# A change to a kernel

A Trainium2 kernel in raw Bass. Each change is traced through the code before it is run; then its result is given, and at the end why.

## The inputs

From the reference program:

~~~python
D_MODEL = 1024
BATCH = 1
SEQ = 128
DEPTH = 2
DEC_BATCH = 1
DEC_SEQ = 128
PAST_LEN = 128
GRID_W = 64
EPS = 1e-6
ROPE_BASE = 10000.0
QBLOCK = 128
H_A = 4
DH_A = 64
DV_A = 2 * DH_A
W_A = H_A * DV_A
C_B = 512
SHORT_K = 3
H_EMB = 33
H_FFN = 64
H_FAST_DECAY = 0.3
H_SLOW_DECAY = 1.5
H_TARGET = 1e-2
H_C = 4
DK_C = 64
DV_C = 128
W_C = H_C * DV_C
CHUNK = 128
N_EXPERTS = 16
N_GROUPS = 4
EXP_PER_GROUP = N_EXPERTS // N_GROUPS
TOP_K = 2
D_FF = 512
SPLIT_SIZES = (H_A * 2 * DH_A, H_A * 2 * DH_A, W_A, 3 * C_B, H_C * DK_C, H_C * DK_C, W_C, W_C)
D_IN = 2 * H_A * 2 * DH_A + W_A + 3 * C_B + 2 * H_C * DK_C + 2 * W_C
kernel_name = 'hybrid_diffattn_hyena_retnet_groupmoe_prefix'
~~~

The reference program's inputs, by name, type and shape:

~~~text
x_prompt: float32 [1, 128, 1024]
x_sample: float32 [1, 128, 1024]
cache_attn_k: float32 [1, 2, 128, 4, 128]
cache_attn_v: float32 [1, 2, 128, 4, 128]
state_retention: float32 [1, 2, 2, 4, 64, 128]
c: float32 [1, 1024]
c_ctx: float32 [1024]
w_ada: float32 [2, 1024, 6144]
b_ada: float32 [2, 6144]
norm1_g: float32 [2, 1024]
norm2_g: float32 [2, 1024]
final_g: float32 [1024]
w_in: float32 [2, 1024, 4608]
attn_lambda: float32 [2, 4, 64]
attn_subln_g: float32 [2, 128]
hy_conv_w: float32 [2, 3, 1536]
hy_conv_b: float32 [2, 1536]
hy_f_w1: float32 [2, 33, 64]
hy_f_b1: float32 [2, 64]
hy_f_w2: float32 [2, 64, 64]
hy_f_b2: float32 [2, 64]
hy_f_w3: float32 [2, 64, 1024]
hy_skip: float32 [2, 512]
ret_decay_exp: float32 [2, 2, 4]
w_branch_a: float32 [2, 512, 1024]
w_branch_b: float32 [2, 512, 1024]
w_branch_c: float32 [2, 512, 1024]
w_gate: float32 [2, 1024, 3072]
b_gate: float32 [2, 3072]
w_out: float32 [2, 1024, 1024]
w_router: float32 [1024, 16]
b_router: float32 [16]
moe_w1: float32 [2, 16, 1024, 512]
moe_w3: float32 [2, 16, 1024, 512]
moe_w2: float32 [2, 16, 512, 1024]
~~~

## The kernel

This version passes the check below. Parts that the changes do not touch are left out, as marked.

~~~python
import math
from contextlib import ExitStack
import numpy as np
import concourse.bass as bass
from concourse import mybir
F32 = mybir.dt.float32
ALU = mybir.AluOpType
ACT = mybir.ActivationFunctionType
AX = mybir.AxisListType
P = 128
D = 1024
DEPTH = 2
SEQ = 128
GROUPS = 2
TOK = GROUPS * SEQ
KT = D // P
EPS = 1e-6
GRID_W = 64
ROPE_BASE = 10000.0
H_A, DH_A, DV_A = 4, 64, 128
C_B = 512
SHORT_K = 3
H_EMB, H_FFN = 33, 64
# ... lines 24 to 29 stand in the diff
ROUND = 12582912.0
SIN_EDGE = 3.1415925
PIECE = 2048
SLOTS = 8
W_IN_ORDER = [1536 + 256 * i for i in range(6)] + [3072, 3328, 3584, 3840, 0, 256, 512, 768,
                                                   1024, 1280, 4096, 4352]
# ... lines 36 to 42 stand in the diff
    at, out = 0, {}
    for name, n in parts:
# ... lines 45 to 56 left out
SHD, N_SHD = columns(("final", 8), ("router", 128), ("b_router", 16), ("cond", 16))
def constant_columns():
# ... lines 59 to 72 left out
    row, col = (i // GRID_W).astype(np.float32), (i % GRID_W).astype(np.float32)
# ... lines 74 to 101 left out
    one = np.ones((P, 1))
    put("xf", one * (i + 1)[None])
    put("xb", one * (SEQ - i)[None])
    d = i[None, :] - i[:, None]
    put("df", np.maximum(d, 0))
    put("db", np.maximum(-d, 0))
    put("mf", d >= 0)
    put("mb", d <= 0)
# ... lines 110 to 121 stand in the diff
        s_probs_ready = sem("probs_ready")
        s_amixT_ready = sem("amixT_ready")
# ... lines 124 to 129 left out
        s_bank_free = [sem(f"bank_free{b}") for b in range(8)]
# ... lines 131 to 135 left out
        s_decay_exp = sem("decay_exp")
        s_decay_ln = sem("decay_ln")
# ... lines 138 to 151 stand in the diff
        s_hid = [sem(f"hid{n}") for n in range(3)]
        s_hid_arg = sem("hid_arg")
# ... lines 154 to 191 left out
        s_stores_read = sem("stores_read")
# ... lines 193 to 199 left out
        s_vector_link = sem("vector_link")
        s_vr_copied = sem("vr_copied")
        s_weights_in = [sem(f"weights_in{slot}") for slot in range(SLOTS)]
        s_weights_used = sem("weights_used")
        s_x_in = sem("x_in")
# ... lines 205 to 216 left out
        def sb(name, *shape):
            return ctx.enter_context(nc.sbuf_tensor(name, list(shape), F32))
        ring = sb("ring", P, SLOTS, PIECE)
        cst = sb("cst", P, N_CST)
        shd = sb("shd", P, N_SHD)
        par = sb("par", P, N_PAR)
        x = sb("x", P, KT, TOK)
        h = sb("h", P, KT, TOK)
# ... lines 225 to 234 stand in the diff
        filt = sb("filt", P, 3, C_B)
        zt = sb("zt", P, C_B)
        ysp = sb("ysp", P, 2, C_B)
        tmp = sb("tmp", P, C_B)
        attr = sb("attr", P, H_C, SEQ)
        qx = sb("qx", P, 2, 2, SEQ)
# ... lines 241 to 248 left out
        rmsi = sb("rmsi", P, TOK)
        ones = sb("ones", P, P)
        zeros = sb("zeros", P, P)
        modT = sb("modT", P, 48, 2)
        amp = sb("amp", P, 2, 8, 2)
        condT = sb("condT", P, 8, 32)
# ... lines 255 to 261 stand in the diff
            sm[:, 0:12], sm[:, 16:28], sm[:, 32:44], sm[:, 48:56], sm[:, 64:68], sm[:, 72:96],
            sm[:, 100:101], sm[:, 104:105])
# ... lines 264 to 267 left out
        arg = sm[:, 432:560]
        red = sm[:, 560:592]
# ... lines 270 to 278 stand in the diff
        def R(name, rows=P):
            return par[0:rows, PAR[name][0]:PAR[name][1]]
        def H(name):
            return shd[:, SHD[name][0]:SHD[name][1]]
        ident = C("ident")
# ... lines 284 to 287 left out
        def g_cols(g):
            return slice(g * SEQ, (g + 1) * SEQ)
# ... lines 290 to 305 stand in the diff
            pool.dma_start(shd[:, :], shared).then_inc(s_shared_in, 16)
            pool.memset(condT[:, :, :], 0.0).then_inc(s_cond_zero, 1)
            pool.memset(ones[:, :], 1.0).then_inc(s_ones_set, 1)
            pool.memset(zeros[:, :], 0.0).then_inc(s_zeros_set, 1)
            for layer in range(DEPTH):
                if layer:
                    pool.wait_ge(s_params_used, layer - 1 + 1)
                pool.dma_start(par[:, :], params[layer, :, :]).then_inc(s_params_in, 16)
                if layer == 0:
                    pool.dma_start(x[:, :, :], x_in).then_inc(s_x_in, 16)
                pool.dma_start(kc[:, :, :], k_cache[layer]).then_inc(s_cache_in, 16)
                pool.dma_start(vc[:, :], v_cache[layer]).then_inc(s_cache_in, 16)
                pool.dma_start(sc[:, :, :, :], s_cache[layer]).then_inc(s_cache_in, 16)
                pool.wait_ge(s_qa_copied, 4 * layer + 4)
                pool.dma_start(k_out[layer], qk[:, 4:8, 0:SEQ]).then_inc(s_stored, 16)
# ... lines 321 to 323 left out
                for way in range(2):
# ... lines 325 to 330 stand in the diff
        @block.tensor
        def _(pe):
            held = [0] * 8
            pieces = [0]
            def take(b):
                if held[b]:
                    pe.wait_ge(s_bank_free[b], held[b])
                held[b] += 1
            def piece(width):
                n = pieces[0]
                pieces[0] += 1
                pe.wait_ge(s_weights_in[n % SLOTS], 16 * (n // SLOTS + 1))
                return ring[:, n % SLOTS, :].rearrange("p (k n) -> p k n", n=width)
            def then(bank_, event):
                pe.matmul(bank_[0:32, 510:512], zeros[:, 0:32], zeros[:, 0:2], start=False, stop=False,
                          skip_group_check=True).then_inc(event, 1)
            def ada(layer, q):
                w = [piece(256) for _ in range(4)]
                take(q % 2)
                for k in range(KT):
                    for j in range(4):
                        last = pe.matmul(bank[q % 2][32 * j:32 * j + 32, 0:256], condT[:, k, :],
                                         w[j][:, k, :], start=(k == 0), stop=(k == KT - 1),
                                         skip_group_check=True)
                last.then_inc(s_weights_used, 4)
                pe.matmul(bank[q % 2][0:32, 510:512], zeros[:, 0:32], zeros[:, 0:2], start=True,
                          stop=True, skip_group_check=True).then_inc(s_mod_rows, 1)
# ... lines 358 to 364 left out
            def filter_step(layer, n):
# ... lines 366 to 376 left out
                elif n == 2:
                    pe.wait_ge(s_hid[2], layer + 1)
                    for c in range(2):
                        take(4 + c)
                        w3 = R("f_w3", 64)[:, c * 512:(c + 1) * 512]
# ... lines 382 to 523 left out
            def att_out(layer, i):
# ... lines 525 to 529 left out
                cols = slice(hh * P, (hh + 1) * P)
# ... lines 531 to 538 left out
            def merge(layer):
                u = U_MERGE
                for half in range(2):
                    for branch, src, event in ((1, uc, s_yb_ready), (2, gr, s_yc_ready),
# ... lines 543 to 557 left out
                        last.then_inc(s_weights_used, 1)
                        then(bank[b], s_proj_done)
            def out_proj(layer):
                for u in range(U_OUT, N_PROJ):
# ... lines 562 to 571 left out
                    last.then_inc(s_weights_used, 1)
                    then(bank[b], s_proj_done)
            def route(layer):
                take(5)
                for g in range(GROUPS):
                    for k in range(KT):
                        if g == 0:
                            pe.wait_ge(s_h_ready_v, KT * (2 * layer + 1) + k + 1)
                            pe.wait_ge(s_h_ready_s, KT * (2 * layer + 1) + k + 1)
                        last = pe.matmul(bank[5][:, g * 16:(g + 1) * 16], h[:, k, g_cols(g)],
# ... lines 582 to 628 stand in the diff
            for layer in range(DEPTH):
                for q in range(6):
# ... lines 631 to 680 left out
                        o_norm(layer, 3)
                merge(layer)
# ... lines 683 to 698 stand in the diff
            sc_e = act_e
            links = [0]
            def link(ins):
                links[0] += 1
                ins.then_inc(s_scalar_link, 1)
                sc_e.wait_ge(s_scalar_link, links[0])
            def squares(count, source, per):
                for half in range(2):
                    if source is s_x_in:
                        sc_e.wait_ge(s_x_in, 16)
                    else:
                        sc_e.wait_ge(source, per + 2 * half + 2)
                    sc_e.activation(h[:, 4 * half:4 * half + 4, :], x[:, 4 * half:4 * half + 4, :],
                                    ACT.Square).then_inc(s_x_squared, 1)
            def norm(count, which):
                sc_e.wait_ge(s_norm_mean, count + 1)
# ... lines 715 to 717 left out
                for k in range(KT):
                    sc_e.wait_ge(s_h_scaled, KT * count + k + 1)
                    sc_e.activation(h[:, k, 0:SEQ], h[:, k, 0:SEQ], ACT.Identity,
                                    scale=amp[:, which, k, 0:1],
                                    bias=modT[:, 24 * which + k, 0:1]).then_inc(s_h_ready_s, 1)
            def o_rms(layer, j):
# ... lines 724 to 728 left out
                sc_e.activation(tmp[:, :], rinv[:, :], ACT.Sqrt).then_inc(s_o_root, 1)
# ... lines 730 to 732 left out
            sc_e.activation(condT[:, :, 0:2], cond, ACT.Tanh, scale=0.5).then_inc(s_cond_tanh, 1)
            for layer in range(DEPTH):
                sc_e.wait_ge(s_consts_in, 16)
                sc_e.wait_ge(s_params_in, 16 * (layer + 1))
                sc_e.activation(lgs[:, :], par[:, PAR["rde"][0]:PAR["rde_q"][1]], ACT.Exp,
                                scale=-math.log(2.0)).then_inc(s_decay_exp, 1)
# ... lines 739 to 743 left out
                for t in range(2):
                    for way, name in enumerate(("xf", "xb")):
                        sc_e.activation(xi[:, t, way, :], C(name), ACT.Exp,
                                        scale=lgm[:, 8 + 2 * t + way:9 + 2 * t + way])
# ... lines 748 to 828 left out
                def softmax(i):
# ... lines 830 to 834 left out
                    for c in range(2):
                        sc_e.activation(probs[:, i % 2, c, 0:n], bank[4 + c][:, 0:n], ACT.Exp,
                                        scale=DH_A ** -0.5, bias=mx[:, 2 + c:3 + c],
# ... lines 838 to 851 left out
                def state_copy():
                    for way in range(2):
                        sc_e.wait_ge(s_state_sum, 2 * layer + way + 1)
                        sc_e.activation(sout[:, way, :], bank[4 + way][0:64, :], ACT.Copy).then_inc(
                            s_state_copied, 1)
                        sc_e.wait_ge(s_state_copied, 2 * layer + way + 1)
                        sc_e.sem_inc(s_bank_free[4 + way], 1)
# ... lines 859 to 868 left out
                for u in (16, 17):
                    _, src, _ = unit(u)
                    t = 2 * (u - U_GR)
                    sc_e.activation(gr[:, t:t + 2, :], src, ACT.Tanh, scale=0.5).then_inc(
# ... lines 873 to 887 left out
                squares(2 * layer + 1, s_x_mixed, 4 * layer)
# ... lines 889 to 900 stand in the diff
        def _(dve):
            links = [0]
            def link(ins):
                links[0] += 1
                ins.then_inc(s_vector_link, 1)
                dve.wait_ge(s_vector_link, links[0])
            def tt(out, a, b, op):
                return dve.tensor_tensor(out, a, b, op)
            def ts(out, a, s1, op0, s2=None, op1=None):
                if op1 is None:
                    return dve.tensor_scalar(out, a, s1, None, op0)
                return dve.tensor_scalar(out, a, s1, s2, op0, op1)
            def stt(out, a, s, b, op0, op1):
                return dve.scalar_tensor_tensor(out, a, s, b, op0, op1)
            def norm(count, which):
                dve.wait_ge(s_norm_sum, count + 1)
                link(ts(rmsi[:, :], bank[4][:, 0:TOK], 1.0 / D, ALU.mult, EPS, ALU.add))
                dve.sem_inc(s_bank_free[4], 1)
                dve.sem_inc(s_norm_mean, 1)
                dve.wait_ge(s_norm_root, count + 1)
                link(dve.reciprocal(rmsi[:, :], rms[:, :]))
                for k in range(KT):
                    tt(h[:, k, :], x[:, k, :], rmsi[:, :], ALU.mult).then_inc(s_h_scaled, 1)
                    dve.wait_ge(s_h_scaled, KT * count + k + 1)
                    if which is None:
                        link(ts(h[:, k, :], h[:, k, :], H("final")[:, k:k + 1], ALU.mult))
                    else:
                        ts(h[:, k, SEQ:TOK], h[:, k, SEQ:TOK], amp[:, which, k, 1:2], ALU.mult,
                           modT[:, 24 * which + k, 1:2], ALU.add).then_inc(s_h_ready_v, 1)
            def sine_arg(layer, n):
# ... lines 931 to 933 left out
                dve.sem_inc(s_bank_free[4], 1)
# ... lines 935 to 944 left out
            for layer in range(DEPTH):
# ... lines 946 to 1153 left out
                for u in range(U_OUT, N_PROJ):
                    src, free = unit(u)
# ... lines 1156 to 1168 left out
                e_, sel_, tmp_, oh1, oh2 = (rt[:, n, :, :] for n in range(5))
                link(dve.tensor_reduce(red[:, 0:2], lg3, AX.X, ALU.max))
                link(tt(e_, lg3, per_token(red[:, 0:2]), ALU.subtract))
                dve.sem_inc(s_bank_free[5], 1)
# ... lines 1173 to 1196 left out
                link(ts(red[:, 8:16], red[:, 16:24], -1.0, ALU.add, BIG, ALU.mult))
                gm4 = red[:, 16:24].unsqueeze(2).broadcast_to([P, 8, 4])
                gb4 = red[:, 8:16].unsqueeze(2).broadcast_to([P, 8, 4])
                link(tt(s4, s4, gm4, ALU.mult))
                link(tt(s4, s4, gb4, ALU.add))
# ... lines 1202 to 1236 stand in the diff
                        t = 2 * b + c
                        for g in range(GROUPS):
                            link(stt(x[:, t, g_cols(g)], src[:, c, g_cols(g)],
                                     modT[:, 40 + t, g:g + 1], x[:, t, g_cols(g)], ALU.mult, ALU.add))
                    dve.sem_inc(s_bank_free[b], 1)
# ... lines 1242 to 1244 left out
def lay_out(a):
    def blocks(w, c0, width):
        k = w.shape[0] // P
        return w[:, c0:c0 + width].reshape(k, P, width).transpose(1, 0, 2).reshape(P, k * width)
    pieces = []
    for l in range(DEPTH):
        pieces += [blocks(a["w_ada"][l], c, 256) for c in range(0, 6 * D, 256)]
        pieces += [blocks(a["w_in"][l], c, 256) for c in W_IN_ORDER]
        pieces += [blocks(a["w_gate"][l], c, 256) for c in range(0, 3 * D, 256)]
# ... lines 1254 to 1268 stand in the diff
    for l in range(DEPTH):
        def put(name, v):
            params[l, :v.shape[0], PAR[name][0]:PAR[name][1]] = v
# ... lines 1272 to 1288 left out
    shared = np.zeros((P, N_SHD), np.float32)
# ... lines 1290 to 1293 left out
    x = np.concatenate([a["x_prompt"][0], a["x_sample"][0]], 0)
    x_in = x.T.reshape(KT, P, TOK).transpose(1, 0, 2)
    k_cache = a["cache_attn_k"][0].transpose(0, 3, 2, 1)
    v_cache = a["cache_attn_v"][0].reshape(DEPTH, SEQ, H_A * DV_A)
    s = a["state_retention"][0]
    s_cache = np.zeros((DEPTH, P, H_C, 2, DV_C), np.float32)
# ... lines 1300 to 1306 stand in the diff
         ("s_out", (DEPTH, 2, DK_C, H_C * DV_C))]
def kernel(**inputs):
# ... lines 1309 to 1311 left out
    data = lay_out({n: np.asarray(v) for n, v in inputs.items()})
# ... lines 1313 to 1316 left out
    for name, shape in _OUTS:
        args.append(nc.dram_tensor(name, shape, F32, kind="ExternalOutput").ap())
# ... lines 1319 to 1325 left out
~~~

## The check

Each version is built for the chip and then run in the instruction-level simulator with its race detector on. The run must end, and the outputs must be finite and agree with the reference within bounds. A version can fail by a data race, a semaphore race, a deadlock, NaN or inf, wrong values, a read of memory that it has not written, or a refusal by the build. The simulator fills memory that was never written with NaN and refuses most reads of bytes that still belong to an earlier tile.

## Change 1, to the kernel above

~~~diff
--- before.py
+++ after.py
@@ -24,6 +24,10 @@
 H_C, DK_C, DV_C = 4, 64, 128
 N_EXPERTS, N_GROUPS, EPG = 16, 4, 4
 D_FF = 512
+PAIRS = N_EXPERTS // 2
+BLOCK = 64
+MORE = 2 * TOK // (BLOCK + 1)
+OVER = (TOK - 1) // BLOCK
 BIG = 1.0e30
 TWO_PI_HI = 6.28125
 TWO_PI_LO = 2.0 * math.pi - 6.28125
@@ -36,7 +40,8 @@
 U_HY, U_QR, U_KR, U_VR, U_QA, U_KA, U_VA, U_GR, U_GATE, U_MERGE, U_OUT = (
     0, 6, 7, 8, 10, 12, 14, 16, 18, 30, 42)
 N_PROJ = 46
-ADA_PIECES = 24
+DENSE_PIECES = 64
+PIECES = DENSE_PIECES + 6 * N_EXPERTS
 def lam_init(layer):
     return 0.8 - 0.6 * math.exp(-0.3 * layer)
 def columns(*parts):
@@ -110,12 +115,44 @@
     put("zf", (SEQ - 1 - i)[:, None])
     put("zb", i[:, None])
     return c.astype(np.float32)
-def trunk_program(nc, weights, params, consts, shared, x_in, k_cache, v_cache, s_cache,
+def trunk_program(nc, weights, experts, params, consts, shared, x_in, k_cache, v_cache, s_cache,
                   y_out, k_out, v_out, s_out):
     with ExitStack() as ctx:
         def sem(name):
             return ctx.enter_context(nc.semaphore(name))
         s_act_ready = sem("act_ready")
+        s_more_in = [sem(f"more_in{n}") for n in range(2)]
+        s_chosen = sem("chosen")
+        s_ranked = sem("ranked")
+        s_tokens_turned = sem("tokens_turned")
+        s_tokens_copied = sem("tokens_copied")
+        s_tokens_copied_s = sem("tokens_copied_s")
+        s_picks = sem("picks")
+        s_scat_sum = sem("scat_sum")
+        s_scat_ready = sem("scat_ready")
+        s_gathered = sem("gathered")
+        s_hgat_lo = sem("hgat_lo")
+        s_hgat_hi = sem("hgat_hi")
+        s_act_turned = sem("act_turned")
+        s_actT_ready = sem("actT_ready")
+        s_y_sum = sem("y_sum")
+        s_y_lo = sem("y_lo")
+        s_y_hi = sem("y_hi")
+        s_combined = sem("combined")
+        s_experts_done = sem("experts_done")
+        s_more_known = sem("more_known")
+        s_more_picked = sem("more_picked")
+        s_more_used = sem("more_used")
+        s_more_gathered = sem("more_gathered")
+        s_more_hgat = sem("more_hgat")
+        s_more_ff = sem("more_ff")
+        s_more_tanh = sem("more_tanh")
+        s_more_act = sem("more_act")
+        s_more_turned = sem("more_turned")
+        s_more_actT = sem("more_actT")
+        s_more_ysum = sem("more_ysum")
+        s_more_y = sem("more_y")
+        s_more_combined = sem("more_combined")
         s_mod_rows = sem("mod_rows")
         s_mod_rows_copied = sem("mod_rows_copied")
         s_cond_zero = sem("cond_zero")
@@ -138,14 +175,9 @@
         s_decay_log = sem("decay_log")
         s_decay_one = sem("decay_one")
         s_dft_done = sem("dft_done")
-        s_expert_done = sem("expert_done")
         s_ff_sum = sem("ff_sum")
         s_ff_tanh = sem("ff_tanh")
-        s_gate_ready = sem("gate_ready")
-        s_gate_wide = sem("gate_wide")
-        s_gates_turned = sem("gates_turned")
         s_gr_tanh = sem("gr_tanh")
-        s_gt_ready = sem("gt_ready")
         s_h_ready_s = sem("h_ready_s")
         s_h_ready_v = sem("h_ready_v")
         s_h_scaled = sem("h_scaled")
@@ -225,10 +257,11 @@
         gates = sb("gates", P, 24, TOK)
         uc = sb("uc", P, 12, TOK)
         qk = sb("qk", P, 8, TOK)
-        qkr = sb("qkr", P, 4, TOK)
+        mix = sb("mix", P, 8, TOK)
+        qkr = mix[:, 0:4, :]
         va = sb("va", P, GROUPS, 512)
         vr = sb("vr", P, GROUPS, 512)
-        gr = sb("gr", P, 4, TOK)
+        gr = mix[:, 4:8, :]
         kc = sb("kc", P, H_A, SEQ)
         vc = sb("vc", P, H_A * DV_A)
         sc = sb("sc", P, H_C, 2, DV_C)
@@ -255,7 +288,8 @@
         sm = sb("sm", P, 640)
         kz = probs[:, 0, :, :]
         sout = qkr[0:64, :, :].rearrange("p a b -> p (a b)").rearrange("p (a b) -> p a b", a=2)
-        gt = sb("gt", N_EXPERTS, TOK)
+        ints = ctx.enter_context(nc.sbuf_tensor("ints", [P, 2], mybir.dt.int32))
+        cnt = sb("cnt", P, 3, OVER * N_EXPERTS)
         rt = sb("rt", P, 6, 2, N_EXPERTS)
         pair = sb("pair", P, 8, 6)
         lgs, lgu, lgm, zeta, lamv, b_half, subg, neglam = (
@@ -270,9 +304,19 @@
         hs = uc[:, 0:4, :].rearrange("p a b -> p (a b)").rearrange("p (a b) -> p a b", a=2)
         habs = uc[:, 4:8, :].rearrange("p a b -> p (a b)").rearrange("p (a b) -> p a b", a=2)
         merged = uc[:, 4:12, :]
-        th = gates[:, 0:2, :]
-        sact = gates[:, 2:4, :]
-        act = gates[:, 4:12, :]
+        def flat(a):
+            return a.rearrange("p a b -> p (a b)")
+        htok = flat(gates[:, 0:8, :]).rearrange("p (g n) -> p g n", g=2)
+        hgat = flat(gates[:, 8:12, :]).rearrange("p (k s) -> p k s", k=KT)
+        th = flat(gates[:, 12:14, :])
+        act = flat(gates[:, 14:16, :])
+        actT = [flat(gates[:, 16 + 2 * i:18 + 2 * i, :]).rearrange("p (f s) -> p f s", f=4)
+                for i in range(2)]
+        scat = [gates[:, 20 + i, :] for i in range(3)]
+        ysb = flat(uc[:, 0:4, :])
+        pick = [uc[:, 4 + i, :].rearrange("p (g s) -> p g s", g=2) for i in range(2)]
+        pickg = [uc[:, 6 + i, :].rearrange("p (g s) -> p g s", g=2) for i in range(2)]
+        more = [flat(qk[:, :, :]), flat(mix[:, :, :])]
         bank = [ctx.enter_context(nc.psum_tensor(f"bank{b}", [P, 512], F32)) for b in range(8)]
         def C(name, rows=P):
             return cst[0:rows, CST[name][0]:CST[name][1]]
@@ -290,16 +334,27 @@
         block = ctx.enter_context(nc.Block())
         @block.sync
         def _(sp):
-            def load(slot, n):
-                sp.dma_start(ring[:, slot, :], weights[n, :, :]).then_inc(s_weights_in[slot], 16)
-            for slot in range(SLOTS):
-                load(slot, slot)
-            laps = weights.rearrange("(l s) p c -> l s p c", s=SLOTS)
-            with sp.Fori(1, laps.shape[0]) as lap:
-                for slot in range(SLOTS):
-                    sp.wait_ge(s_weights_used, lap * SLOTS + (slot + 1 - SLOTS))
-                    sp.dma_start(ring[:, slot, :], laps[bass.ds(lap, 1), slot, :, :].rearrange(
-                        "a p c -> (a p) c")).then_inc(s_weights_in[slot], 16)
+            laps = weights.rearrange("d (l s) p c -> d l s p c", s=SLOTS)
+            for layer in range(DEPTH):
+                base = layer * PIECES
+                if layer == 0:
+                    for slot in range(SLOTS):
+                        sp.dma_start(ring[:, slot, :], weights[0, slot, :, :]).then_inc(
+                            s_weights_in[slot], 16)
+                with sp.Fori(0 if layer else 1, laps.shape[1]) as lap:
+                    for slot in range(SLOTS):
+                        sp.wait_ge(s_weights_used, lap * SLOTS + (base + slot + 1 - SLOTS))
+                        sp.dma_start(ring[:, slot, :], laps[layer, bass.ds(lap, 1), slot, :, :].rearrange(
+                            "a p c -> (a p) c")).then_inc(s_weights_in[slot], 16)
+                n = base + DENSE_PIECES
+                for p in range(PAIRS + 1):
+                    todo = [(2 * p + c % 2, c // 2) for c in range(8)] if p < PAIRS else []
+                    todo += [(2 * p - 2 + c % 2, 4 + c // 2) for c in range(4)] if p else []
+                    for e, part in todo:
+                        sp.wait_ge(s_weights_used, n - SLOTS + 1)
+                        sp.dma_start(ring[:, n % SLOTS, :], experts[layer, e, part]).then_inc(
+                            s_weights_in[n % SLOTS], 16)
+                        n += 1
         @block.gpsimd
         def _(pool):
             pool.dma_start(cst[:, :], consts).then_inc(s_consts_in, 16)
@@ -325,6 +380,22 @@
                     pool.dma_start(s_out[layer, way], sout[:, way, :]).then_inc(s_stored, 16)
                 pool.wait_ge(s_stored, 16 * 4 * (layer + 1))
                 pool.sem_inc(s_stores_read, 1)
+                pool.wait_ge(s_more_known, layer + 1)
+                blocks = pool.value_load(ints[0:1, 0:1], min_val=0, max_val=MORE)
+                for i in range(MORE):
+                    with pool.If(blocks > i):
+                        pool.wait_ge(s_more_picked, MORE * layer + i + 1)
+                        e = pool.value_load(ints[0:1, 1:2], min_val=0, max_val=N_EXPERTS - 1)
+                        for part in range(6):
+                            n = 6 * (MORE * layer + i) + part
+                            if n >= 2:
+                                pool.wait_ge(s_more_used, n - 1)
+                            pool.dma_start(more[part % 2], experts[layer, bass.ds(e, 1), part, :, :]
+                                           .rearrange("a p c -> (a p) c")).then_inc(
+                                               s_more_in[part % 2], 16)
+                    with pool.Else():
+                        for part in range(2):
+                            pool.sem_inc(s_more_in[part], 48)
             pool.wait_ge(s_y_ready, 1)
             pool.dma_start(y_out, h[:, :, :]).then_inc(s_stored, 16)
             pool.wait_ge(s_stored, 16 * (4 * DEPTH + 1))
@@ -582,47 +653,125 @@
                                          H("router")[:, k * 16:(k + 1) * 16], start=(k == 0),
                                          stop=(k == KT - 1))
                 last.then_inc(s_logits, 1)
-            def gates_turn(layer):
-                pe.wait_ge(s_gate_ready, layer + 1)
+            def ranks(layer):
+                pe.wait_ge(s_chosen, layer + 1)
                 take(5)
+                for col, parts in ((0, (("mf", 0),)), (1, (("mf", 1), (None, 0))),
+                                   (2, ((None, 0), (None, 1)))):
+                    for n, (m, g) in enumerate(parts):
+                        last = pe.matmul(bank[5][:, 16 * col:16 * col + 16],
+                                         C(m) if m else ones[:, :], rt[:, 3, g, :],
+                                         start=(n == 0), stop=(n == len(parts) - 1))
+                last.then_inc(s_ranked, 1)
+            def tokens_turn(layer):
+                for n in range(4):
+                    b = (4, 6, 7, 4)[n]
+                    take(b)
+                    for c in range(4):
+                        k = 4 * (n % 2) + c
+                        last = pe.transpose(bank[b][:, c * P:(c + 1) * P], h[:, k, g_cols(n // 2)],
+                                            ident)
+                    last.then_inc(s_tokens_turned, 1)
+            def gather(layer, p):
+                pe.wait_ge(s_picks, PAIRS * layer + p + 1)
+                take(4)
                 for g in range(GROUPS):
-                    last = pe.transpose(bank[5][0:16, g_cols(g)], rt[:, 5, g, :], ident)
-                last.then_inc(s_gates_turned, 1)
-            def moe_in(layer, e):
-                if e == 0:
-                    pe.wait_ge(s_gt_ready, layer + 1)
-                take(7)
-                pe.matmul(bank[7][:, 0:TOK], ident[0:N_EXPERTS, e:e + 1].broadcast_to([N_EXPERTS, P]), gt[:, :], start=True, stop=True).then_inc(
-                    s_gate_wide, 1)
+                    last = pe.transpose(bank[4][:, g_cols(g)], pickg[p % 2][:, g, :], ident)
+                last.then_inc(s_scat_sum, 1)
+                for half in (1, 0):
+                    take(4 + half)
+                    for c in range(4):
+                        k = 4 * half + c
+                        for g in range(GROUPS):
+                            if p == 0 and c == 0:
+                                pe.wait_ge(s_tokens_copied, 4 * (layer + 1))
+                            last = pe.matmul(bank[4 + half][:, c * P:(c + 1) * P],
+                                             htok[:, g, k * P:(k + 1) * P], pick[p % 2][:, g, :],
+                                             start=(g == 0), stop=(g == 1))
+                    last.then_inc(s_gathered, 1)
+            def moe_in(layer, p):
+                pe.wait_ge(s_hgat_lo, PAIRS * layer + p + 1)
+                pe.wait_ge(s_hgat_hi, PAIRS * layer + p + 1)
                 for half in range(2):
-                    w1, w3 = piece(256), piece(256)
-                    for c in range(2):
-                        n = 4 * e + 2 * half + c
-                        b = 4 + n % 3
-                        take(b)
-                        for j, w in enumerate((w1, w3)):
-                            for k in range(KT):
-                                last = pe.matmul(bank[b][:, j * TOK:(j + 1) * TOK],
-                                                 w[:, k, c * P:(c + 1) * P], h[:, k, :],
-                                                 start=(k == 0), stop=(k == KT - 1))
-                        if c == 0:
-                            last.then_inc(s_ff_sum, 1)
+                    for b in (6, 7):
+                        if half == 0:
+                            take(b)
+                        w = piece(256), piece(256)
+                        for k in range(KT):
+                            for j in range(2):
+                                last = pe.matmul(bank[b][64 * j:64 * j + 64, half * 256:half * 256 + 256],
+                                                 hgat[:, k, 64 * j:64 * j + 64], w[j][:, k, :],
+                                                 start=(k == 0), stop=(k == KT - 1),
+                                                 skip_group_check=True)
+                        last.then_inc(s_weights_used, 2)
+                then(bank[7], s_ff_sum)
+            def act_turn(layer, p):
+                pe.wait_ge(s_act_ready, PAIRS * layer + p + 1)
+                take(6)
+                for f in range(4):
+                    last = pe.transpose(bank[6][:, f * P:(f + 1) * P], act[:, f * P:(f + 1) * P], ident)
+                last.then_inc(s_act_turned, 1)
+            def moe_out(layer, p):
+                pe.wait_ge(s_actT_ready, PAIRS * layer + p + 1)
+                for half in range(2):
+                    w = piece(512), piece(512)
+                    take(4 + half)
+                    for f in range(4):
+                        for j in range(2):
+                            last = pe.matmul(bank[4 + half][64 * j:64 * j + 64, :],
+                                             actT[p % 2][:, f, 64 * j:64 * j + 64], w[j][:, f, :],
+                                             start=(f == 0), stop=(f == 3), skip_group_check=True)
                     last.then_inc(s_weights_used, 2)
-                    then(bank[b], s_ff_sum)
-            def moe_out(layer, e):
-                for half in range(2):
-                    w = piece(512)
-                    for d in range(4):
-                        dt = 4 * half + d
-                        for f in range(4):
-                            if half == 0 and d == 0:
-                                pe.wait_ge(s_act_ready, 64 * layer + 4 * e + f + 1)
-                            last = pe.matmul(bank[dt // 2][:, (dt % 2) * TOK:(dt % 2 + 1) * TOK],
-                                             w[:, f, d * P:(d + 1) * P],
-                                             act[:, 4 * (e % 2) + f, :], start=False, stop=False,
-                                             skip_group_check=True)
-                    last.then_inc(s_weights_used, 1)
-                then(bank[0], s_expert_done)
+                    then(bank[4 + half], s_y_sum)
+                combine(s_y_lo, s_y_hi, PAIRS * layer + p + 1, s_scat_ready, scat[p % 3])
+                then(bank[0], s_combined)
+            def combine(lo, hi, count, scat_event, matrix):
+                pe.wait_ge(scat_event, count)
+                for dt in range(KT):
+                    if dt == 0:
+                        pe.wait_ge(lo, count)
+                    if dt == 4:
+                        pe.wait_ge(hi, count)
+                    pe.matmul(bank[dt // 2][:, (dt % 2) * TOK:(dt % 2 + 1) * TOK],
+                              ysb[:, dt * P:(dt + 1) * P], matrix, start=False, stop=False,
+                              skip_group_check=True)
+            def more_block(layer, i):
+                n = MORE * layer + i
+                def loaded(part):
+                    pe.wait_ge(s_more_in[part % 2], 16 * (3 * n + part // 2 + 1))
+                    return more[part % 2]
+                pe.wait_ge(s_more_picked, n + 1)
+                for g in range(GROUPS):
+                    pe.transpose(bank[6][:, g_cols(g)], pickg[0][:, g, :], ident)
+                for k in range(KT):
+                    for g in range(GROUPS):
+                        pe.matmul(bank[4 + k // 4][:, (k % 4) * P:(k % 4 + 1) * P],
+                                  htok[:, g, k * P:(k + 1) * P], pick[0][:, g, :],
+                                  start=(g == 0), stop=(g == 1))
+                then(bank[5], s_more_gathered)
+                pe.wait_ge(s_more_hgat, n + 1)
+                for part in range(4):
+                    w = loaded(part).rearrange("p (k n) -> p k n", n=256)
+                    cols = slice(256 * (part // 2), 256 * (part // 2) + 256)
+                    for k in range(KT):
+                        last = pe.matmul(bank[6 + part % 2][:, cols], hgat[:, k, :], w[:, k, :],
+                                         start=(k == 0), stop=(k == KT - 1))
+                    last.then_inc(s_more_used, 1)
+                then(bank[7], s_more_ff)
+                pe.wait_ge(s_more_act, n + 1)
+                for f in range(4):
+                    last = pe.transpose(bank[4][:, f * P:(f + 1) * P], act[:, f * P:(f + 1) * P], ident)
+                last.then_inc(s_more_turned, 1)
+                pe.wait_ge(s_more_actT, n + 1)
+                for part in range(4, 6):
+                    w = loaded(part).rearrange("p (f n) -> p f n", n=512)
+                    for f in range(4):
+                        last = pe.matmul(bank[2 + part][:, :], actT[0][:, f, :], w[:, f, :],
+                                         start=(f == 0), stop=(f == 3))
+                    last.then_inc(s_more_used, 1)
+                then(bank[7], s_more_ysum)
+                combine(s_more_y, s_more_y, n + 1, s_more_y, scat[0])
+                then(bank[0], s_more_combined)
             pe.wait_ge(s_cond_ready, 1)
             pe.wait_ge(s_ones_set, 1)
             pe.wait_ge(s_zeros_set, 1)
@@ -683,16 +832,34 @@
                 out_proj(layer)
                 norm_sum(2 * layer + 1)
                 route(layer)
-                gates_turn(layer)
+                tokens_turn(layer)
+                ranks(layer)
                 for b in range(4):
                     take(b)
                     pe.matmul(bank[b][:, :], zeros[:, :], h[:, 0:2, :], start=True, stop=False,
                               skip_group_check=True)
-                for e in range(N_EXPERTS):
-                    moe_in(layer, e)
-                    if e:
-                        moe_out(layer, e - 1)
-                moe_out(layer, N_EXPERTS - 1)
+                gather(layer, 0)
+                for p in range(PAIRS):
+                    moe_in(layer, p)
+                    if p + 1 < PAIRS:
+                        gather(layer, p + 1)
+                    act_turn(layer, p)
+                    if p:
+                        moe_out(layer, p - 1)
+                moe_out(layer, PAIRS - 1)
+                for b in range(4, 8):
+                    take(b)
+                pe.wait_ge(s_more_known, layer + 1)
+                blocks = pe.value_load(ints[0:1, 0:1], min_val=0, max_val=MORE)
+                for i in range(MORE):
+                    with pe.If(blocks > i):
+                        more_block(layer, i)
+                    with pe.Else():
+                        for event in (s_more_gathered, s_more_ff, s_more_turned, s_more_ysum,
+                                      s_more_combined):
+                            pe.sem_inc(event, 1)
+                        pe.sem_inc(s_more_used, 6)
+                then(bank[0], s_experts_done)
             norm_sum(2 * DEPTH)
         @block.scalar
         def _(act_e):
@@ -889,12 +1056,57 @@
                 norm(2 * layer + 1, 1)
                 sc_e.wait_ge(s_logits_shifted, layer + 1)
                 sc_e.activation(rt[:, 0, :, :], rt[:, 0, :, :], ACT.Exp).then_inc(s_logits_exp, 1)
-                for n in range(4 * N_EXPERTS):
-                    sc_e.wait_ge(s_ff_sum, 64 * layer + n + 1)
-                    if 64 * layer + n - 1 > 0:
-                        sc_e.wait_ge(s_act_ready, 64 * layer + n - 1)
-                    sc_e.activation(th[:, n % 2, :], bank[4 + n % 3][:, 0:TOK], ACT.Tanh,
-                                    scale=0.5).then_inc(s_ff_tanh, 1)
+                for n in (1, 3):
+                    sc_e.wait_ge(s_tokens_turned, 4 * layer + n + 1)
+                    b = (4, 6, 7, 4)[n]
+                    sc_e.activation(htok[:, n // 2, 512:1024], bank[b][:, :], ACT.Copy).then_inc(
+                        s_tokens_copied_s, 1)
+                    sc_e.wait_ge(s_tokens_copied_s, 2 * layer + (n + 1) // 2)
+                    sc_e.sem_inc(s_bank_free[b], 1)
+                    sc_e.sem_inc(s_tokens_copied, 1)
+                def gathered(p):
+                    n = PAIRS * layer + p
+                    sc_e.wait_ge(s_scat_sum, n + 1)
+                    sc_e.activation(scat[p % 3], bank[4][:, 0:TOK], ACT.Copy).then_inc(s_scat_ready, 1)
+                    sc_e.wait_ge(s_scat_ready, n + 1)
+                    sc_e.sem_inc(s_bank_free[4], 1)
+                    sc_e.wait_ge(s_gathered, 2 * n + 2)
+                    sc_e.activation(flat(hgat[:, 0:4, :]), bank[4][:, :], ACT.Copy).then_inc(
+                        s_hgat_lo, 1)
+                    sc_e.wait_ge(s_hgat_lo, n + 1)
+                    sc_e.sem_inc(s_bank_free[4], 1)
+                def out_low(p):
+                    n = PAIRS * layer + p
+                    sc_e.wait_ge(s_y_sum, 2 * n + 1)
+                    if n:
+                        sc_e.wait_ge(s_combined, n)
+                    sc_e.activation(ysb[:, 0:512], bank[4][:, :], ACT.Copy).then_inc(s_y_lo, 1)
+                    sc_e.wait_ge(s_y_lo, n + 1)
+                    sc_e.sem_inc(s_bank_free[4], 1)
+                gathered(0)
+                for p in range(PAIRS):
+                    n = PAIRS * layer + p
+                    sc_e.wait_ge(s_ff_sum, n + 1)
+                    sc_e.activation(th, bank[6][:, :], ACT.Tanh, scale=0.5).then_inc(s_ff_tanh, 1)
+                    if p + 1 < PAIRS:
+                        gathered(p + 1)
+                    sc_e.wait_ge(s_act_turned, n + 1)
+                    sc_e.activation(flat(actT[p % 2]), bank[6][:, :], ACT.Copy).then_inc(
+                        s_actT_ready, 1)
+                    sc_e.wait_ge(s_actT_ready, n + 1)
+                    sc_e.sem_inc(s_bank_free[6], 1)
+                    if p:
+                        out_low(p - 1)
+                out_low(PAIRS - 1)
+                sc_e.wait_ge(s_more_known, layer + 1)
+                blocks = sc_e.value_load(ints[0:1, 0:1], min_val=0, max_val=MORE)
+                for i in range(MORE):
+                    with sc_e.If(blocks > i):
+                        sc_e.wait_ge(s_more_ff, MORE * layer + i + 1)
+                        sc_e.activation(th, bank[6][:, :], ACT.Tanh, scale=0.5).then_inc(
+                            s_more_tanh, 1)
+                    with sc_e.Else():
+                        sc_e.sem_inc(s_more_tanh, 1)
             squares(2 * DEPTH, s_x_moe, 4 * (DEPTH - 1))
             norm(2 * DEPTH, None)
         @block.vector
@@ -1202,35 +1414,143 @@
                 first_max(oh1, sel_, N_EXPERTS, falling[:, 0:16])
                 link(stt(sel_, oh1, -4.0 * BIG, sel_, ALU.mult, ALU.add))
                 first_max(oh2, sel_, N_EXPERTS, falling[:, 0:16])
-                link(tt(oh1, oh1, oh2, ALU.add))
+                tt(oh1, oh1, oh2, ALU.add).then_inc(s_chosen, 1)
+                dve.wait_ge(s_chosen, layer + 1)
+                for n in (0, 2):
+                    dve.wait_ge(s_tokens_turned, 4 * layer + n + 1)
+                    b = (4, 6, 7, 4)[n]
+                    link(dve.tensor_copy(htok[:, n // 2, 0:512], bank[b][:, :]))
+                    dve.sem_inc(s_bank_free[b], 1)
+                    dve.sem_inc(s_tokens_copied, 1)
                 link(tt(tmp_, oh1, e_, ALU.mult))
                 link(dve.tensor_reduce(red[:, 2:4], tmp_, AX.X, ALU.add))
                 link(dve.reciprocal(red[:, 4:6], red[:, 2:4]))
                 link(tt(tmp_, tmp_, per_token(red[:, 4:6]), ALU.mult))
-                ts(rt[:, 5, :, :], tmp_, 0.5, ALU.mult).then_inc(s_gate_ready, 1)
-                dve.wait_ge(s_gates_turned, layer + 1)
-                link(dve.tensor_copy(gt[:, :], bank[5][0:16, 0:TOK]))
+                gate, rank = rt[:, 5, :, :], rt[:, 4, :, :]
+                link(ts(gate, tmp_, 0.5, ALU.mult))
+                dve.wait_ge(s_ranked, layer + 1)
+                link(tt(rank, bank[5][:, 0:32].rearrange("p (a b) -> p a b", a=2), oh1, ALU.mult))
+                count = cnt[:, 2, 0:N_EXPERTS]
+                link(dve.tensor_copy(count, bank[5][:, 32:48]))
                 dve.sem_inc(s_bank_free[5], 1)
-                dve.sem_inc(s_gt_ready, 1)
-                for e in range(N_EXPERTS):
-                    for f in range(4):
-                        n = 4 * e + f
-                        b = 4 + n % 3
-                        dve.wait_ge(s_ff_tanh, 64 * layer + n + 1)
-                        if N_EXPERTS * layer + e - 1 > 0:
-                            dve.wait_ge(s_expert_done, N_EXPERTS * layer + e - 1)
-                        link(stt(sact[:, n % 2, :], th[:, n % 2, :], 1.0, bank[b][:, 0:TOK], ALU.add,
-                                 ALU.mult))
-                        link(tt(sact[:, n % 2, :], sact[:, n % 2, :], bank[b][:, TOK:2 * TOK],
-                                ALU.mult))
-                        dve.sem_inc(s_bank_free[b], 1)
-                        if f == 0:
-                            dve.wait_ge(s_gate_wide, N_EXPERTS * layer + e + 1)
-                        link(tt(act[:, 4 * (e % 2) + f, :], sact[:, n % 2, :], bank[7][:, 0:TOK],
-                                ALU.mult))
-                        dve.sem_inc(s_act_ready, 1)
+                slots = C("xf")[:, 0:BLOCK]
+                def picks(p):
+                    n = PAIRS * layer + p
+                    if p >= 2:
+                        dve.wait_ge(s_gathered, 2 * (n - 1))
+                    for g in range(GROUPS):
+                        for j in range(2):
+                            e, c = 2 * p + j, slice(64 * j, 64 * j + 64)
+                            ts(pick[p % 2][:, g, c], slots, rank[:, g, e:e + 1], ALU.is_equal)
+                            last = ts(pickg[p % 2][:, g, c], slots, rank[:, g, e:e + 1], ALU.is_equal,
+                                      gate[:, g, e:e + 1], ALU.mult)
+                    last.then_inc(s_picks, 1)
+                    dve.wait_ge(s_picks, n + 1)
+                def gathered(p):
+                    n = PAIRS * layer + p
+                    dve.wait_ge(s_gathered, 2 * n + 1)
+                    dve.tensor_copy(flat(hgat[:, 4:8, :]), bank[5][:, :]).then_inc(s_hgat_hi, 1)
+                    dve.wait_ge(s_hgat_hi, n + 1)
+                    dve.sem_inc(s_bank_free[5], 1)
+                def out_high(p):
+                    n = PAIRS * layer + p
+                    dve.wait_ge(s_y_sum, 2 * n + 2)
+                    if n:
+                        dve.wait_ge(s_combined, n)
+                    dve.tensor_copy(ysb[:, 512:1024], bank[5][:, :]).then_inc(s_y_hi, 1)
+                    dve.wait_ge(s_y_hi, n + 1)
+                    dve.sem_inc(s_bank_free[5], 1)
+                picks(0)
+                flags, upto, other = (cnt[:, n, :] for n in range(3))
+                for c in (2, 1, 0):
+                    link(ts(flags[:, 16 * c:16 * c + 16], count, BLOCK * (c + 1.0), ALU.is_gt))
+                src, dst = flags, upto
+                step = 1
+                while step < OVER * N_EXPERTS:
+                    link(dve.tensor_copy(dst[:, 0:step], src[:, 0:step]))
+                    link(tt(dst[:, step:], src[:, step:], src[:, :OVER * N_EXPERTS - step], ALU.add))
+                    src, dst = dst, (other if dst is upto else upto)
+                    step *= 2
+                upto = src
+                dve.tensor_copy(ints[:, 0:1], upto[:, OVER * N_EXPERTS - 1:]).then_inc(s_more_known, 1)
+                gathered(0)
+                for p in range(PAIRS):
+                    n = PAIRS * layer + p
+                    if p + 1 < PAIRS:
+                        picks(p + 1)
+                    dve.wait_ge(s_ff_tanh, n + 1)
+                    if n:
+                        dve.wait_ge(s_act_turned, n)
+                    link(stt(act, th, 1.0, bank[6][:, :], ALU.add, ALU.mult))
+                    dve.sem_inc(s_bank_free[6], 1)
+                    tt(act, act, bank[7][:, :], ALU.mult).then_inc(s_act_ready, 1)
+                    dve.wait_ge(s_act_ready, n + 1)
                     dve.sem_inc(s_bank_free[7], 1)
-                dve.wait_ge(s_expert_done, N_EXPERTS * (layer + 1))
+                    if p + 1 < PAIRS:
+                        gathered(p + 1)
+                    if p:
+                        out_high(p - 1)
+                out_high(PAIRS - 1)
+                def more_block(i):
+                    n = MORE * layer + i
+                    if i:
+                        dve.wait_ge(s_more_combined, n)
+                    one = tmp[:, 0:48]
+                    link(stt(one, upto, i + 1.0, flags, ALU.is_equal, ALU.mult))
+                    byexp = tmp[:, 64:80]
+                    link(tt(byexp, one[:, 0:16], one[:, 16:32], ALU.add))
+                    link(tt(byexp, byexp, one[:, 32:48], ALU.add))
+                    link(tt(tmp[:, 96:112], byexp, C("xf")[:, 0:16], ALU.mult))
+                    link(dve.tensor_reduce(red[:, 0:1], tmp[:, 96:112], AX.X, ALU.add))
+                    link(ts(ints[:, 1:2], red[:, 0:1], -1.0, ALU.add))
+                    link(ts(tmp[:, 112:128], one[:, 16:32], 2.0, ALU.mult))
+                    link(tt(tmp[:, 112:128], tmp[:, 112:128], one[:, 0:16], ALU.add))
+                    link(stt(tmp[:, 112:128], one[:, 32:48], 3.0, tmp[:, 112:128], ALU.mult, ALU.add))
+                    link(dve.tensor_reduce(red[:, 1:2], tmp[:, 112:128], AX.X, ALU.add))
+                    link(ts(red[:, 1:2], red[:, 1:2], -float(BLOCK), ALU.mult))
+                    wide_ = tmp[:, 128:160].rearrange("p (a b) -> p a b", a=2)
+                    both = byexp.unsqueeze(1).broadcast_to([P, 2, 16])
+                    link(tt(wide_, rank, both, ALU.mult))
+                    link(dve.tensor_reduce(red[:, 2:4], wide_, AX.X, ALU.add))
+                    link(ts(red[:, 2:4], red[:, 2:4], red[:, 1:2], ALU.add))
+                    link(tt(wide_, gate, both, ALU.mult))
+                    link(dve.tensor_reduce(red[:, 4:6], wide_, AX.X, ALU.add))
+                    link(dve.memset(pick[0], 0.0))
+                    link(dve.memset(pickg[0], 0.0))
+                    for g in range(GROUPS):
+                        link(ts(pick[0][:, g, 0:64], slots, red[:, 2 + g:3 + g], ALU.is_equal))
+                        link(ts(pickg[0][:, g, 0:64], slots, red[:, 2 + g:3 + g], ALU.is_equal,
+                                red[:, 4 + g:5 + g], ALU.mult))
+                    dve.sem_inc(s_more_picked, 1)
+                    dve.wait_ge(s_more_gathered, n + 1)
+                    link(dve.tensor_copy(scat[0], bank[6][:, 0:TOK]))
+                    link(dve.tensor_copy(flat(hgat[:, 0:4, :]), bank[4][:, :]))
+                    link(dve.tensor_copy(flat(hgat[:, 4:8, :]), bank[5][:, :]))
+                    dve.sem_inc(s_more_hgat, 1)
+                    dve.wait_ge(s_more_tanh, n + 1)
+                    link(stt(act, th, 1.0, bank[6][:, :], ALU.add, ALU.mult))
+                    link(tt(act, act, bank[7][:, :], ALU.mult))
+                    dve.sem_inc(s_more_act, 1)
+                    dve.wait_ge(s_more_turned, n + 1)
+                    link(dve.tensor_copy(flat(actT[0]), bank[4][:, :]))
+                    dve.sem_inc(s_more_actT, 1)
+                    dve.wait_ge(s_more_ysum, n + 1)
+                    link(dve.tensor_copy(ysb[:, 0:512], bank[6][:, :]))
+                    link(dve.tensor_copy(ysb[:, 512:1024], bank[7][:, :]))
+                    dve.sem_inc(s_more_y, 1)
+                blocks = dve.value_load(ints[0:1, 0:1], min_val=0, max_val=MORE)
+                dve.wait_ge(s_combined, PAIRS * (layer + 1))
+                for i in range(MORE):
+                    before = links[0]
+                    with dve.If(blocks > i):
+                        more_block(i)
+                    with dve.Else():
+                        for event in (s_more_picked, s_more_hgat, s_more_act, s_more_actT, s_more_y):
+                            dve.sem_inc(event, 1)
+                        dve.sem_inc(s_vector_link, links[0] - before)
+                dve.wait_ge(s_experts_done, layer + 1)
+                for b in range(4, 8):
+                    dve.sem_inc(s_bank_free[b], 1)
                 for b in range(4):
                     src = tiles(b)
                     for c in range(2):
@@ -1254,15 +1574,12 @@
         for half in range(2):
             pieces += [blocks(a[n][l], 512 * half, 512) for n in ("w_branch_b", "w_branch_c", "w_branch_a")]
         pieces += [blocks(a["w_out"][l], c, 256) for c in range(0, D, 256)]
-        def second(e):
-            return [blocks(a["moe_w2"][l, e], c, 512) for c in (0, 512)]
-        for e in range(N_EXPERTS):
-            for c in (0, 256):
-                pieces += [blocks(a["moe_w1"][l, e], c, 256), blocks(a["moe_w3"][l, e], c, 256)]
-            if e:
-                pieces += second(e - 1)
-        pieces += second(N_EXPERTS - 1)
-    weights = np.stack(pieces)
+    weights = np.stack(pieces).reshape(DEPTH, DENSE_PIECES, P, PIECE)
+    experts = np.stack([np.stack([
+        np.stack([blocks(a["moe_w1"][l, e], 0, 256), blocks(a["moe_w3"][l, e], 0, 256),
+                  blocks(a["moe_w1"][l, e], 256, 256), blocks(a["moe_w3"][l, e], 256, 256),
+                  blocks(a["moe_w2"][l, e], 0, 512), blocks(a["moe_w2"][l, e], 512, 512)])
+        for e in range(N_EXPERTS)]) for l in range(DEPTH)])
     def rows(v):
         return v.reshape(-1, P).T
     params = np.zeros((DEPTH, P, N_PAR), np.float32)
@@ -1300,7 +1617,7 @@
     for hh in range(H_C):
         r = 64 * (hh % 2)
         s_cache[:, r:r + 64, hh] = s[:, :, hh].transpose(0, 2, 1, 3)
-    out = dict(weights=weights, params=params, consts=constant_columns(), shared=shared, x_in=x_in,
+    out = dict(weights=weights, experts=experts, params=params, consts=constant_columns(), shared=shared, x_in=x_in,
                k_cache=k_cache, v_cache=v_cache, s_cache=s_cache)
     return {n: np.ascontiguousarray(v) for n, v in out.items()}
 _OUTS = [("y_out", (P, KT, TOK)), ("k_out", (DEPTH, P, H_A, SEQ)), ("v_out", (DEPTH, SEQ, H_A * DV_A)),
~~~

### Trace

1. Hunks in order.
 - Constants: BLOCK=64, MORE=512//65=7, OVER=255//64=3, PIECES=64+96=160.
 - Semaphores: about 34 added, five removed (`s_expert_done`, the gate set).
 - Buffers: `mix` replaces `qkr` and `gr`; `gt` goes; `ints` and `cnt` arrive; new views lie over `gates`, `uc`, `qk`, `mix`.
 - SP: a per-layer dense loop plus an expert loop.
 - Pool: conditional loads into `more`.
 - PE: `ranks`, `tokens_turn`, `gather`, `moe_in`, `act_turn`, `moe_out`, `more_block`.
 - ACT and DVE: matching sides, banks 4-7.
 - Host: `weights` reshaped, `experts` added.

2. Weight ring. Dense pieces are 64 per layer, 8 laps of 8 slots. Layer 1 has base 160, and 160/8=20 keeps slots aligned. Lap 0, slot 0 waits `s_weights_used` >= 153, which frees piece 152. Expert order for p=0 is parts 0,0,1,1,2,2,3,3 of experts 0 and 1. `moe_in` takes (part 0 of both) for bank 6, part 1 for bank 7, then parts 2 and 3. From p=1 four pieces of `moe_out(p-1)` follow, parts 4,4,5,5. The total is 8·8+8·4=96. Orders agree.

3. View sizes. `hgat` is 4·256=1024=8·128; `th` and `act` are 512; each `actT` is 512=4·128; each `scat` is 256; `gates` ends at index 22 of 24. `ysb` is 1024 and `pick`/`pickg` use uc[4..7]. `more` views hold 2048 floats, one piece. `mix` equals the two old buffers; `cnt` adds 576 bytes, `ints` 8, and `gt` gives back 1 KiB. SBUF does not grow.

4. Does `tokens_turn` hang on bank 4, taken at n=0 and n=3? n=3 waits for DVE's free after its n=0 copy, which needs only `s_chosen` and the first turn. DVE's n=2 uses bank 7, turned before n=3. `ranks` takes bank 5, freed after `e_`. No cycle. `s_tokens_copied` has two writers, but the wait of 4·(layer+1) needs all four increments.

5. Ranks. `mf` is d>=0, so the matmul counts chosen tokens up to and including each: ranks start at 1, group 1 adds all of group 0, and columns 32:48 hold the totals. `slots` is 1..64; unchosen tokens have rank 0 and match nothing. `rank` reuses the `oh2` storage after its last read. All reads are linked.

6. Pair pipeline, middle trip p=3. PE issues moe_in(3), gather(4), act_turn(3), moe_out(2). gather(4) takes bank 4, last held by moe_out(1), which ACT freed in out_low(1) during its trip p=2. picks(4) waits `s_gathered` >= 6, pairs 0..2 done, so pick[0] is free. ACT writes hgat for pair 4 only after PE has passed moe_in(3); the Trainium skill's PSUM page states that matmuls start and complete in program order. scat[4%3]=scat[1] was last read by moe_out(1), earlier on PE. actT[1] was last read by moe_out(1), before act_turn(3). No WAR remains.

7. Bank 6 in that pair: tanh on ACT, then DVE after `s_ff_tanh`, then free, then act_turn, then ACT's copy and free. `th` for pair 4 needs bank 6 free again, after `s_act_ready`. `ysb` waits `s_combined`. Last trip: moe_out(7) follows moe_out(6), and its four pieces are loaded at p=8. No deadlock.

8. Accumulation bits. In `moe_in`, j=0 and j=1 occupy partitions 0-63 and 64-127, separate quadrants, as the PSUM page of the Trainium skill requires for open groups. The half=1 start clears only bits of finished columns. `then` adds zero to columns already written. Banks 0-3 are opened by the zero matmul before combining.

9. Scan of flags. Steps 1,2,4,8,16,32 alternate cnt[1] and cnt[2] and end in cnt[2]; `count` in cnt[2] is read before being overwritten, and `flags` stays intact. ints[0] is the number of extra blocks, from the same totals on every partition. Is it rewritten while Pool still reads it? Pool issues the layer 1 parameter load after its layer 0 read, and ACT waits on that load before feeding layer 1. PE and ACT read it before work that DVE needs.

10. Extra blocks, none taken. Every engine runs Else. Each `s_more_*` counter advances by a block's worth: Pool 48 per parity (three loads of 16), PE 6 on `s_more_used`, DVE the recorded link difference. Nobody waits on the `s_more_*` counters raised in `Else` in this case; DVE's later `link` waits do count its link difference. Banks 4-7 are taken and released after `s_experts_done`. Clean.

11. Extra blocks, one taken. Pool's part 4 waits `s_more_used` >= 3, part 5 >= 4, then Pool goes straight to i=1 and runs `pool.sem_inc(s_more_in[part], 48)`. PE waits `s_more_in[0]` >= 48 for part 4; the count is 32 with the load in flight. Else lifts it to 80 without waiting for that load. The DMA page of the Trainium skill says that only the full increment means that data landed. So that wait can be met by the wrong increments. ACT has the like: Tanh is issued, then Else runs `sc_e.sem_inc(s_more_tanh, 1)`, which DVE's `s_more_tanh` wait can take instead. This opens only when between one and six blocks are used.

12. Are blocks used with the drawn inputs? An expert needs more than 64 of 256 tokens; 512 choices over 16 experts give a mean of 32. Common modulation shifts per group and group-limited choice skew this, but the router's weights and their scale are not printed. The count cannot be formed; twice the mean is plausible but not certain.

13. Operands. Pick scalars are fp32 [P,1] pointers; Pool touches no PSUM; each DVE instruction has one PSUM tensor input; transposes are fp32 into fp32 banks. `experts` is (2,16,6,128,2048), matching both indexings.

14. Weighing. The ordinary path holds in slots, banks and values; its riskiest access is hgat rewritten under moe_in, closed by PE order and `s_gathered`. The one weakness is the Else increments after a taken block, a semaphore race if any expert overflows 64. With a mean of 32, a run without overflow is a little more likely, so a pass is forecast with a substantial chance of C.

Verdict before the run: it passes the check (chance of passing: 57 in 100).

### Result

The version failed with a semaphore race.

~~~text
SemaphoreRace: DVE (I-10091) waits for semaphore $127 more_tanh >= 1, which can be met by Activation (I-8372) (incremented it to 1) and also by Activation (I-8381) (incremented it to 2): on hardware the wait may pass after either.
~~~

## Trying a fix

Step 11 found this: Activation I-8372 is the Tanh, I-8381 the `Else` increment, and DVE I-10091 waits for `more_tanh` >= 1. Each taken block must see its own counts complete before `Else` adds more; Pool's `s_more_in` needs the same.

~~~diff
--- before.py
+++ after.py
@@ -394,4 +394,6 @@
                                            .rearrange("a p c -> (a p) c")).then_inc(
                                                s_more_in[part % 2], 16)
+                        for part in range(2):
+                            pool.wait_ge(s_more_in[part], 48 * (MORE * layer + i + 1))
                     with pool.Else():
                         for part in range(2):
@@ -1106,4 +1108,5 @@
                         sc_e.activation(th, bank[6][:, :], ACT.Tanh, scale=0.5).then_inc(
                             s_more_tanh, 1)
+                        sc_e.wait_ge(s_more_tanh, MORE * layer + i + 1)
                     with sc_e.Else():
                         sc_e.sem_inc(s_more_tanh, 1)
~~~

Every `Else` increment on ACT and Pool now follows the increments that the other engine's wait counts. The totals match: one Tanh, and three loads of 16 per parity. The new waits need only work already issued, so they add no cycle. PE's and DVE's `Else` counts are ordered by the handshakes or by program order. A fault in the taken block's data, or one in layer 1, may still have been hidden. Chance of passing: 83 in 100.

The patched version stopped with an error in the simulator.

~~~text
RuntimeError: Attempt to update semaphore #101 more_in0 but it's being used by a software dma
~~~

### A second try, on top of the first

The race on `more_tanh` is no longer reported, but the first patch fell short for Pool. Waiting for the loads does not make `pool.sem_inc(s_more_in[part], 48)` legal: semaphore #101 `more_in0` already belongs to a software DMA, that of `pool.dma_start(more[part % 2], ...)`, when the `Else` of a block not taken tries to update it. The Trainium skill's DMA page asks for a dedicated semaphore. So `s_more_in` may be raised by loads alone. The padding served only to make layer 1 start from a fixed count. Within one layer `blocks > i` takes a prefix of the blocks, so block `i` always follows exactly `i` taken ones. With one pair of semaphores per layer, PE can wait for 16 * (3 * i + part // 2 + 1), with `i` in place of `n`, and Pool needs no `Else`. That also makes Pool's added wait needless.

~~~diff
--- before.py
+++ after.py
@@ -122,5 +122,5 @@
             return ctx.enter_context(nc.semaphore(name))
         s_act_ready = sem("act_ready")
-        s_more_in = [sem(f"more_in{n}") for n in range(2)]
+        s_more_in = [[sem(f"more_in{layer}_{n}") for n in range(2)] for layer in range(DEPTH)]
         s_chosen = sem("chosen")
         s_ranked = sem("ranked")
@@ -393,10 +393,5 @@
                             pool.dma_start(more[part % 2], experts[layer, bass.ds(e, 1), part, :, :]
                                            .rearrange("a p c -> (a p) c")).then_inc(
-                                               s_more_in[part % 2], 16)
-                        for part in range(2):
-                            pool.wait_ge(s_more_in[part], 48 * (MORE * layer + i + 1))
-                    with pool.Else():
-                        for part in range(2):
-                            pool.sem_inc(s_more_in[part], 48)
+                                               s_more_in[layer][part % 2], 16)
             pool.wait_ge(s_y_ready, 1)
             pool.dma_start(y_out, h[:, :, :]).then_inc(s_stored, 16)
@@ -741,5 +736,5 @@
                 n = MORE * layer + i
                 def loaded(part):
-                    pe.wait_ge(s_more_in[part % 2], 16 * (3 * n + part // 2 + 1))
+                    pe.wait_ge(s_more_in[layer][part % 2], 16 * (3 * i + part // 2 + 1))
                     return more[part % 2]
                 pe.wait_ge(s_more_picked, n + 1)
~~~

Only software DMAs now raise these semaphores. Each parity gets 48 per taken block, and part 4 of block 0 waits for exactly 48. A next load on one parity waits through `s_more_used` for the buffer's last reader, so loads on one semaphore do not mix. Two more semaphores are needed, and the count in use is not fully printed. Layer 1 and the taken block's values remain less tested, but their handshakes trace cleanly. Chance of passing: 83 in 100.

The patched version passed the check.

The pass confirms that the race is gone and that `s_more_in` raised by loads alone is accepted; the patched version was not run on a chip. This is a cure at the cost of two more semaphores. Pool's race was never reported, so no run proves its cure alone. ACT's added wait matters only before an `Else`: before another taken block, the `s_more_ff` wait already orders the next tanh.

## Why change 1 failed

An increment that a wait did not count is safe if it is ordered after that wait or after the increments that it counted. Here the `Else` increment of `s_more_tanh` for block 1 was ordered after neither. ACT issued it straight behind block 0's Tanh, whose own increment comes only when that instruction completes, and nothing tied it to DVE's wait. So either increment could meet the wait for 1, as the message says.

The Trainium skill's PSUM page says of the chip that a sequencer's semaphore increment is no completion signal. A chip could let DVE read `th` before it is written.

The second fault has its own rule, given by the simulator: a semaphore in use by a software DMA may not be updated by an engine instruction, even after a wait for the loads.

The trace in hindsight. Step 11 reached the race: it quoted `sc_e.sem_inc(s_more_tanh, 1)` and named DVE's wait. Step 12 rightly said that the number of blocks could not be formed. Step 14 went wrong: it leaned on the mean of 32 to expect no overflow. A mean over 16 experts does not bound the fullest one, and `with sc_e.If(blocks > i):` is entered as soon as one expert passes 64. Any result from one to six blocks reaches the race, so step 14 should have given that more weight.

Step 11's arithmetic for `pool.sem_inc(s_more_in[part], 48)` also recounts correctly: PE wants 48, 32 are in, and `Else` makes 80. It treated this as a matter of order alone. The first try did the same, and its run showed that the increment is refused with Pool's wait in place. The patched version drops it and gives each layer its own pair of semaphores.

To carry over. When a data-dependent branch makes up a skipped block's semaphore count in its `Else`, check the mixed case, a taken block followed by a skipped one. The make-up increment must be ordered after the other engine's wait on the taken block, or after the increments that this wait counts. Check too whether the semaphore belongs to a software DMA: then no engine may raise it, and a semaphore per layer can remove the need to. An average load does not show that the branch stays untaken.
